# A change to a kernel

A Trainium2 kernel in raw Bass. Each change is traced through the code before it is run; then its result is given, and at the end why.

## The inputs

From the reference program:

~~~python
D_MODEL = 2048
BATCH = 1
SEQ = 256
DEPTH = 1
CHUNK = 64
N_MIXERS = 2
N_RWKV = (DEPTH + N_MIXERS - 1) // N_MIXERS
N_MAMBA = DEPTH // N_MIXERS
RWKV_HEAD = 64
RWKV_HEADS = D_MODEL // RWKV_HEAD
LORA_DECAY = 96
LORA_ICLR = 96
LORA_VALUE = 64
LORA_GATE = 256
GN_EPS = 64e-5
SSM_INNER = 2 * D_MODEL
SSM_HEAD = 64
SSM_HEADS = SSM_INNER // SSM_HEAD
SSM_GROUPS = 8
SSM_HPG = SSM_HEADS // SSM_GROUPS
SSM_STATE = 128
SSM_CONV = 4
SSM_BC = SSM_GROUPS * SSM_STATE
SSM_CONV_DIM = SSM_INNER + 2 * SSM_BC
SSM_PROJ = SSM_INNER + SSM_CONV_DIM + SSM_HEADS
FFN_HIDDEN = 5504
FFN_CONV = 3
RMS_EPS = 1e-6
N_MOD = 6
ATTN_WIDTH = D_MODEL // 2
HEAD_DIM = 64
N_Q_HEADS = ATTN_WIDTH // HEAD_DIM
N_KV_HEADS = 2
GROUP = N_Q_HEADS // N_KV_HEADS
KV_WIDTH = N_KV_HEADS * HEAD_DIM
WINDOW = 128
BLOCK = 128
RNN_WIDTH = D_MODEL - ATTN_WIDTH
RNN_HEAD_DIM = 128
N_RNN_HEADS = RNN_WIDTH // RNN_HEAD_DIM
MIX_WIDTH = ATTN_WIDTH + RNN_WIDTH
D_FF = 4 * D_MODEL
EPS = 1e-6
def setup_inputs(seed=0):
    out = dict(first_inputs(seed))
    for name, value in second_inputs(seed + 1).items():
        if name != "x":
            out[name + "_2"] = value
    return out
def setup_inputs(seed=0):
    import zlib
    import numpy as np
    out = dict(_drawn_inputs(seed))
    spreads = {}
    factors = {'rwkv_w1': 3.418,
     'rwkv_w2': 3.391,
     'rwkv_a0': 2.79,
     'rwkv_ln_b': 8.0,
     'ffn_conv_b': 8.0,
     'rnn_lb_logits_2': 8.0,
     'rnn_norm_gain_2': 2.827,
     'attn_sinks_2': 2.728,
     'attn_out_gain_2': 3.177}
    for name, (base, spread) in spreads.items():
        noise = np.random.default_rng([zlib.crc32(name.encode()), seed]).standard_normal(out[name].shape)
        drawn = base * np.exp(spread * noise) if base else spread * noise
        out[name] = jnp.asarray(drawn.astype(out[name].dtype))
    for name, factor in factors.items():
        out[name] = (out[name] * factor).astype(out[name].dtype)
    return out
~~~

## The kernel

This version passes the check below. Parts that the changes do not touch are left out, as marked.

~~~python
from contextlib import ExitStack
import numpy as np
import concourse.bass as bass
from concourse import mybir
ALU = mybir.AluOpType
ACT = mybir.ActivationFunctionType
AX = mybir.AxisListType.X
F32 = mybir.dt.float32
FR = mybir.dt.float32r
U32 = mybir.dt.uint32
P = 128
T = 256
# ... lines 13 to 15 left out
NF = FFN // P
PROJ = 5376
NP_ = PROJ // P
DFF = 8192
# ... lines 20 to 25 stand in the diff
    ("c", 16), ("ada_b", 96), ("ada_table", 96), ("norm_mix_pre", 16), ("norm_mix_post", 16),
    ("norm_ffn_pre", 16), ("norm_ffn_post", 16), ("rwkv_mu", 96), ("rwkv_w0", 16), ("rwkv_a0", 16),
    ("rwkv_k_k", 16), ("rwkv_k_a", 16), ("rwkv_r_k", 16), ("rwkv_ln_w", 16), ("rwkv_ln_b", 16),
    ("ffn_conv_w", 258), ("ffn_conv_b", 86), ("attn_out_gain_2", 8), ("rnn_lb_logits_2", 16),
# ... lines 30 to 32 left out
CST_FIELDS = [("ident", 128), ("ones", 128), ("blk", 128), ("gmask", 128), ("lmask", 384), ("istack", 64)]
def offsets(fields):
    at, out = 0, {}
# ... lines 36 to 39 left out
VOFF, NVEC = offsets(VEC_FIELDS)
COFF, NCST = offsets(CST_FIELDS)
# ... lines 42 to 47 left out
        self.sem, self.n = sem, len(names)
# ... lines 49 to 51 left out
def weave(*streams):
    streams = [x for x in streams if x is not None]
    while streams:
        for x in list(streams):
            if next(x, "end") == "end":
                streams.remove(x)
# ... lines 58 to 66 left out
def two_blocks(nc, A):
    ctx = ExitStack()
    with ctx:
        def sem(name):
            return ctx.enter_context(nc.semaphore("s_" + name))
        def sb(stack, name, shape, dt=F32):
            return stack.enter_context(nc.sbuf_tensor(name, shape, dt))
# ... lines 74 to 83 left out
        def plan_gemm(W, segments, k_tiles):
            groups = []
            for segs in segments:
                width = sum(n for _, n in segs) * P
                chunks = []
                for k in range(0, len(k_tiles), 4):
                    ks = k_tiles[k:k + 4]
                    parts, at = [], 0
                    for first, n in segs:
                        src = W[ks[0] * P:(ks[-1] + 1) * P, first * P:(first + n) * P].rearrange(
# ... lines 94 to 112 left out
        for a, b in thirds:
            segs = [[(i, min(2, b - i)), (NF + i, min(2, b - i))] for i in range(a, b, 2)]
            f1 = plan_gemm(A["ffn_w_in"][0], segs, list(range(ND)))
            g_f.append((f1, plan_gemm(A["ffn_w_out"][0], quads, list(range(a, b)))))
        segs = [[(i, min(4, NP_ - i))] for i in range(0, NP_, 4)]
        g_p = plan_gemm(A["w_in_2"][0], segs, list(range(ND)))
        g_o2 = plan_gemm(A["w_out_2"][0], quads, list(range(ND)))
        g_m = []
        for q in range(4):
            segs = [[(i, 4)] for i in range(16 * q, 16 * q + 16, 4)]
            f1 = plan_gemm(A["w_up_2"][0], segs, list(range(ND)))
            g_m.append((f1, plan_gemm(A["w_down_2"][0], quads, list(range(16 * q, 16 * q + 16)))))
        stream = []
        for piece in range(4):
# ... lines 127 to 134 stand in the diff
            stream += [c] + ([rest.pop(0)] if rest and n % 8 == 7 else [])
        end_f = len(stream)
        stream += flat(g_p)
        end_p = len(stream)
        stream += flat(g_o2)
        for f1, f2 in g_m:
            stream += flat(f1) + flat(f2)
        end_m = len(stream)
        place = {c["number"]: i for i, c in enumerate(stream) if c["kind"] == "w"}
        s_first, s_x0, s_l1 = sem("first"), sem("x0"), sem("l1")
        s_raw = [sem(f"raw{i}") for i in range(RAWN)]
        s_wh, s_wl, s_used, s_tile = sem("wh"), sem("wl"), sem("used"), sem("tile")
        s_evh, s_acc, s_ev = sem("evh"), sem("acc"), sem("ev")
        s_ada, s_adamm, s_mod = sem("ada"), sem("adamm"), sem("mod")
        s_bar = sem("bar")
        s_sc, s_bt, s_ga, s_gb = sem("sc"), sem("bt"), sem("ga"), sem("gb")
        s_sq, s_sqmm, s_ms, s_rt, s_rst = sem("sq"), sem("sqmm"), sem("ms"), sem("rt"), sem("rst")
        s_nm, s_h, s_pad, s_sh, s_mix, s_lora, s_lo = (
            sem("nm"), sem("h"), sem("pad"), sem("sh"), sem("mix"), sem("lora"), sem("lo"))
# ... lines 154 to 159 left out
        s_m64, s_lw0, s_lw1, s_z0 = sem("m64"), sem("lw0"), sem("lw1"), sem("z0")
# ... lines 161 to 163 left out
        aP = Steps(sem("aP"), "z a n nb bt0 bt1 g0 g1 g2 g3 bb bv".split())
        aA = Steps(sem("aA"), "kk sq s1 a1 pp pm cu kp0 rt bkt0 bkt1 uv1".split())
        aV = Steps(sem("aV"), "cum max rec ar1 kkn ar0 bk1 bk bo1 gm0 gm1 gm2 gm3 bo".split())
        aG = Steps(sem("aG"), "pm kp ka zu0 zu".split())
        zP = Steps(sem("zP"), "m1 v vb g".split())
        zA = Steps(sem("zA"), "sq rt ln".split())
        zV = Steps(sem("zV"), "mean var rec nrm add out".split())
# ... lines 171 to 191 left out
                        chunk_done[ch["number"]] = (s_tile, gm.base[g] + ch["width"] // P)
# ... lines 193 to 198 left out
        MOD = sb(ctx, "MOD", [P, 96])
        BT = sb(ctx, "BT", [P, 96])
        SC = sb(ctx, "SC", [P, 16])
# ... lines 202 to 204 left out
        STA = sb(ctx, "STA", [P, T])
        RST = sb(ctx, "RST", [P, T])
        MX = sb(ctx, "MX", [P, 4, T])
        XX = sb(ctx, "XX", [P, 3, T])
        R = sb(ctx, "R", [P, ND, T])
        pair_wt = ctx.enter_context(nc.psum_tensor("ps01", [P, 2, 512], F32))
        pair_q = ctx.enter_context(nc.psum_tensor("ps23", [P, 2, 512], F32))
        banks = [pair_wt[:, 0, :], pair_wt[:, 1, :], pair_q[:, 0, :], pair_q[:, 1, :]]
# ... lines 213 to 220 stand in the diff
            WL[tag] = sb(stack, f"WL{tag}", [P, WN, 2048], FR)
        st_a = ExitStack()
        HV = sb(st_a, "HV", [P, ND, T + 1])
        TH = sb(st_a, "TH", [96, T])
# ... lines 225 to 228 left out
        raw_ring(st_raw, "a")
# ... lines 230 to 236 left out
        weight_rings(st_r, "a")
        st_r.close()
        st_raw.close()
        st_s = ExitStack()
# ... lines 241 to 260 stand in the diff
        Y1s = [MX[:, 2 * q:2 * q + 2, :].rearrange("p i t -> p (i t)") for q in range(2)]
        Y2 = XX[:, 0:2, :].rearrange("p i t -> p (i t)")
        st_b = ExitStack()
        XB = sb(st_b, "XB", [P, ND, 2 * T], FR)
# ... lines 265 to 267 left out
        raw_ring(st_b, "b")
# ... lines 269 to 274 left out
        raw_ring(st_d, "c")
# ... lines 276 to 302 left out
        def vec(name, j=0, n=None):
            at, size = VOFF[name]
            return V[:, at + j:at + j + (size - j if n is None else n)]
        def cst(name):
            at, size = COFF[name]
            return C[:, at:at + size]
        ident, ones, blk = cst("ident"), cst("ones"), cst("blk")
        lmask, istack, gmask = cst("lmask"), cst("istack"), cst("gmask")
        cwo, cbo = VOFF["ffn_conv_w"][0], VOFF["ffn_conv_b"][0]
        def b2(x):
            return x[:, :].rearrange("p (i t) -> p i t", i=2)
# ... lines 314 to 341 left out
        def barrier(e, tally, counted=True):
            if counted:
                e.drain().then_inc(s_bar, 1)
            e.wait_ge(s_bar, 4 * tally.up("bar"))
# ... lines 346 to 377 left out
        nm_at = {"x": 0, "f": 16, "p": 32, "at": 48, "m": 56}
        xn_at = {"o": 0, "f2": 16, "o2": 32, "m2": 48}
        pn_at = {"f": 0, "p": 16, "m": 32}
# ... lines 381 to 387 stand in the diff
                  "bt1": (aA, "bkt1"), "g0": (aV, "gm0"), "g1": (aV, "gm1"), "g2": (aV, "gm2"), "g3": (aV, "gm3"),
                  "bb": (aV, "bo"), "bv": (aA, "uv1"), "m1": (zV, "mean"), "v": (zV, "var"), "vb": (zV, "nrm"),
                  "g": (zV, "out")}
        side_bank, side_before, read_by = {}, {}, []
# ... lines 392 to 403 stand in the diff
        def e_bank(b, name):
            return side_bank["e", b, name]
        head2 = blk[:, 0:128:64]
        Y_BANK, U_BANK = banks[4], banks[5]
# ... lines 408 to 418 left out
        levels = list(enumerate((128,) + LEVELS))
        G_USES = ([f"it{g}" for g in range(4)] + [f"d{g}" for g in range(4)] + ["L0_0", "L0_1"]
                  + [f"L{n}_{g}" for n in range(1, 8) for g in range(4)])
        def g_bank(name):
            return banks[6 + G_USES.index(name) % 2]
# ... lines 424 to 430 left out
        for k, (tiles, base) in enumerate(head_streams):
            for n, tile in enumerate(tiles):
                at_done[tile] = hA[k](n, "at")
        bkv = BK[:, :, :].rearrange("p (g c) (s n) -> p g (c s) n", c=2, s=2)
        QR, FR_, IR, GR = (PJ[:, 10 + 8 * n:18 + 8 * n, :] for n in range(4))
        de1 = DE[:, 1, :].rearrange("p (j t) -> p j t", j=8)
        f_uses = []
        for (a, a_end), (f1, f2) in zip(thirds, g_f):
# ... lines 439 to 465 stand in the diff
        def tensor_program(pe):
            tally = Tally()
            at = [0]
# ... lines 469 to 472 left out
            def walk_to(end):
                while at[0] < end:
                    item, tag = stream[at[0]], tag_of(at[0])
                    at[0] += 1
                    if item["kind"] == "ada" and item["kc"] == 7:
                        piece = item["piece"]
                        pe.wait_ge(s_ada, 16 * piece + 16)
                        take7()
                        for m in range(8):
                            mm = pe.matmul(banks[7][:, m:m + 1], ACC[tag][:, piece % 2, m * P:(m + 1) * P],
                                           ones[:, 0:1], start=True, stop=True)
                        mm.then_inc(s_adamm, 1)
# ... lines 485 to 495 left out
            def gemm(gm, acts, ready, limit):
                for g, chunks in enumerate(gm.groups):
                    nt = n_tiles(gm, g)
                    for ch in chunks:
# ... lines 500 to 502 left out
                        pe.wait_ge(s_wl, ch["number"] + 1)
                        for kk_, k in enumerate(ch["ks"]):
                            if g == 0:
                                pe.wait_ge(*ready(k))
                            for t in range(nt):
# ... lines 508 to 511 left out
                                bank = banks[i % 7]
# ... lines 513 to 520 left out
            def take(kind, b, name):
                before = side_before[kind, b, name]
                if before:
                    pe.wait_ge(*before)
                return side_bank[kind, b, name]
# ... lines 526 to 536 left out
            def side(r):
                b = r + 1 if r < 7 else None
                e = r - 2 if r > 1 else None
                if b is not None:
# ... lines 541 to 543 left out
                    bank = take("a", b, "z")
# ... lines 545 to 548 left out
                    bank = take("a", b, "a")
                    for i in range(2):
                        mm = pe.matmul(bank[:, i * T:(i + 1) * T], A2[:, i * P:(i + 1) * P], AL[:, :], start=True,
                                       stop=True)
                    mm.then_inc(aP.sem, 1)
                if e is not None:
                    pe.wait_ge(*sA(e, "y1"))
                    pe.matmul(take("e", e, "m1")[:, :], blk, Y1s[e % 2], start=True, stop=True).then_inc(zP.sem, 1)
                yield
                if b is not None:
                    pe.wait_ge(*aA(b, "sq"))
                    head_sums(take("a", b, "n"), kp[:, :]).then_inc(aP.sem, 1)
                yield
                if e is not None:
                    pe.wait_ge(*zA(e, "sq"))
                    head_sums(take("e", e, "v"), Y2).then_inc(zP.sem, 1)
                if b is not None:
# ... lines 566 to 571 stand in the diff
                    over_heads(take("e", e, "vb"), VS).then_inc(zP.sem, 1)
                yield
                if b is not None:
                    pe.wait_ge(*aV(b, "bk"))
                    for gg in range(2):
                        bank = take("a", b, f"bt{gg}")
                        for m in range(4):
                            mm = pe.transpose(bank[:, m * P:(m + 1) * P], BK[:, 4 * gg + m, :], ident)
                        mm.then_inc(aP.sem, 1)
                    yield
                    pe.wait_ge(*aV(b, "ar0"))
                    for gg in range(2):
                        bank = [take("a", b, f"g{2 * gg + h}") for h in range(2)]
                        for m in range(4):
                            for h in range(2):
                                o = slice(64 * h, 64 * h + 64)
                                mm = pe.matmul(bank[h][:, m * P:(m + 1) * P], BK[o, 4 * gg + m, :],
# ... lines 589 to 592 left out
                if e is not None:
                    pe.wait_ge(s_lw1, 16 * e + 16)
                    bank = take("e", e, "g")
# ... lines 596 to 600 left out
                if b is not None:
                    pe.wait_ge(*aV(b, "bo1"))
                    pe.matmul(take("a", b, "bb")[:, :], blk, BO[:, :], start=True, stop=True).then_inc(aP.sem, 1)
                    bank = take("a", b, "bv")
# ... lines 605 to 609 left out
            def stage_t(b):
                GM, QS = sets[b % 3]["GM"], QSS[b % 2]
                pe.wait_ge(*aV(b, "gm3"))
                if b:
                    pe.wait_ge(*tV(b - 1, "q5"))
                for lv in range(6):
                    if lv:
                        pe.wait_ge(*tV(b, f"t{lv - 1}"))
                    for m, u0 in QUADRANTS:
                        rows = slice(u0, u0 + 64)
                        mm = pe.matmul(pair_at(pair_wt, m, u0), GM[rows, gm_index(m, u0), 0:64],
                                       istack[rows, :] if lv == 0 else TS[rows, m, :], start=True, stop=True)
                    mm.then_inc(tP.sem, 1)
                    yield
                    pe.wait_ge(*tV(b, f"w{lv}"))
                    if lv:
                        pe.wait_ge(*tV(b, f"q{lv - 1}"))
                    if 0 < lv < 5:
                        for m, u0 in QUADRANTS:
                            rows = slice(u0, u0 + 64)
                            mm = pe.matmul(pair_at(pair_wt, m, u0), QS[rows, m, :], WS[rows, m, :], start=True,
                                           stop=True)
                        mm.then_inc(tP.sem, 1)
                    for m, u0 in QUADRANTS:
                        rows = slice(u0, u0 + 64)
                        mm = pe.matmul(pair_at(pair_q, m, u0), WS[rows, m, :],
                                       istack[rows, :] if lv == 0 else QS[rows, m, :], start=True, stop=True)
                    mm.then_inc(tP.sem, 1)
                    yield
            def stage_s(b):
# ... lines 640 to 723 left out
            def hgrn():
                def take(name):
                    before = g_before(name)
                    if before:
                        pe.wait_ge(*before)
                    return g_bank(name)
# ... lines 730 to 732 left out
                for g4 in range(4):
                    bank = take(f"it{g4}")
# ... lines 735 to 742 left out
                for g4 in range(4):
                    bank = take(f"d{g4}")
# ... lines 745 to 753 left out
                for li, h in levels:
# ... lines 755 to 758 left out
                    if li == 0:
                        ev = DE[:, 0, :].rearrange("p (b t) -> p b t", t=2 * h)
                        for g4 in range(2):
                            bank = take(f"L0_{g4}")
# ... lines 763 to 768 left out
                    else:
                        part = DE[:, li % 2, :].rearrange("p (g t) -> p g t", t=P)
                        for g4 in range(4):
                            bank = take(f"L{li}_{g4}")
# ... lines 773 to 781 left out
                for step in range(5):
                    if step < 4:
                        if step:
                            pe.wait_ge(*gA(0, f"sq{step - 1}"))
# ... lines 786 to 793 left out
                    if step:
                        pe.wait_ge(*gA(0, f"sq{step - 1}"))
                        if step > 1:
                            pe.wait_ge(*gV(0, f"rs{step - 2}"))
# ... lines 798 to 804 left out
            for j in range(ND):
                for which, lw, outs in ((0, LW1, [(0, 0, 96)]), (1, LA1, [(1, 0, 96)]),
# ... lines 807 to 810 left out
                    for b, o, m in outs:
                        mm = pe.matmul(banks[b][0:m, 0:T], lw[:, j, o:o + m], MX[:, i, :], start=(j == 0),
# ... lines 813 to 816 left out
            walk(2)
            for gm, which in ((g_r, "r"), (g_k, "k"), (g_v, "v")):
                gemm(gm, xa, lambda k, which=which: (s_xl, split_at[which] + k + 1), g_v.end)
            barrier(pe, tally)
# ... lines 821 to 826 stand in the diff
            rms("o", ND)
            rms("f", ND)
            done = 0
            for f1, f2 in g_f:
# ... lines 831 to 838 left out
            for n in range(2):
                mm = pe.transpose(banks[1][:, n * P:(n + 1) * P], PJ[:, 9, n * P:(n + 1) * P], ident)
# ... lines 841 to 856 left out
        def scalar_program(act):
            tally = Tally()
            at = [0]
            def walk(number):
                while at[0] <= place[number]:
                    i = at[0]
                    item = stream[i]
                    at[0] += 1
                    if item["kind"] == "w":
                        n, size, tag = item["number"], item["size"], tag_of(i)
# ... lines 867 to 873 stand in the diff
                    u = xx_at[stage] + j
                    act.wait_ge(*ready(j))
                    if u >= 3:
                        act.wait_ge(*xx_done[u - 3])
                    act.activation(XX[:, u % 3, :], src, ACT.Square).then_inc(s_sq, 1)
                act.wait_ge(s_ms, rms_no[stage] + 1)
                act.activation(STA[:, :], STA[:, :], ACT.Sqrt).then_inc(s_rt, 1)
            def gemm(gm, limit, evac, hook=None):
                for g, chunks in enumerate(gm.groups):
                    for ci, ch in enumerate(chunks):
                        walk(min(ch["number"] + 2, limit - 1))
# ... lines 885 to 887 left out
            def evac_to(dst):
                def evac(gm, g):
                    for t in range(n_tiles(gm, g)):
                        i = gm.base[g] + t
                        act.wait_ge(s_tile, i + 1)
                        act.activation(dst(gm, g, t), banks[i % 7][:, 0:T], ACT.Copy).then_inc(s_evh, 1)
# ... lines 894 to 901 left out
            def mix_hook(which):
                def hook(ci, ch):
                    act.wait_ge(*chunk_done[ch["number"]])
# ... lines 905 to 920 left out
            def side(r):
# ... lines 922 to 993 left out
            def stage_s(b):
                for c in range(4):
                    u0 = 64 if c % 2 == 0 else 0
                    u1 = u0 + 64
                    yield
                    act.wait_ge(*sP(b, f"u{c}"))
                    act.activation(RS[u0:u1, :, :], U_BANK[u0:u1, 0:256].rearrange(
                        "p (m n) -> p m n", m=4), ACT.Copy).then_inc(sA.sem, 1)
                    yield
                    yield
                act.wait_ge(*sP(b, "y3"))
                if b > 1:
                    act.wait_ge(*zV(b - 2, "out"))
                act.activation(Y1s[b % 2], Y_BANK[:, :], ACT.Copy).then_inc(sA.sem, 1)
                yield
# ... lines 1009 to 1198 left out
            for f1, f2 in g_m:
                for g, chunks in enumerate(f1.groups):
                    for ch in chunks:
                        walk(min(ch["number"] + 2, lim - 1))
                    for t in range(4):
# ... lines 1204 to 1207 left out
                        act.activation(UM[:, u, :], banks[i % 7][:, 0:T], ACT.Copy).then_inc(s_evh, 1)
# ... lines 1209 to 1217 left out
        def vector_program(dve):
            tally = Tally()
            at = [0]
            unread = []
            def ada_finish():
                while unread:
                    piece = unread.pop(0)
# ... lines 1225 to 1234 stand in the diff
                    if item["kind"] == "w":
                        n, size = item["number"], item["size"]
                        dve.wait_ge(s_wh, n + 1)
                        dve.tensor_tensor(WL[tag][:, n % WN, 0:size], RAW[tag][:, slot, 0:size],
# ... lines 1239 to 1257 stand in the diff
                walk_to(place[number] + 1)
            def rms(stage, n):
                ada_finish()
                dve.wait_ge(s_sqmm, sq_at[stage] + n_sq[stage])
                dve.tensor_scalar(STA[:, :], banks[7][:, 0:T], 1.0 / n, 1e-6, ALU.mult, ALU.add).then_inc(s_ms, 1)
                dve.wait_ge(s_rt, rms_no[stage] + 1)
                dve.reciprocal(RST[:, :], STA[:, :]).then_inc(s_rst, 1)
                dve.wait_ge(s_rst, rms_no[stage] + 1)
            def gemm(gm, limit, evac, hook=None):
                for g, chunks in enumerate(gm.groups):
                    for ci, ch in enumerate(chunks):
                        walk(min(ch["number"] + 2, limit - 1))
# ... lines 1270 to 1272 left out
            def evac_to(dst):
                def evac(gm, g):
                    for t in range(n_tiles(gm, g)):
                        i, d = gm.base[g] + t, dst(gm, g, t)
                        dve.wait_ge(s_evh, tally.up("evh"))
                        dve.tensor_tensor(d, banks[i % 7][:, T:2 * T], d, ALU.add).then_inc(s_ev, 1)
                return evac
            def accumulate(gm, g):
                for t in range(n_tiles(gm, g)):
                    i, d = gm.base[g] + t, to_r(gm, g, t)
                    dve.wait_ge(s_tile, i + 1)
                    dve.tensor_tensor(d, banks[i % 7][:, 0:T], d, ALU.add).then_inc(s_acc, 1)
                    dve.wait_ge(s_acc, tally.up("acc"))
                    dve.tensor_tensor(d, banks[i % 7][:, T:2 * T], d, ALU.add).then_inc(s_ev, 1)
            def mixed(stage, n, j, which, xu):
# ... lines 1288 to 1291 left out
                dve.scalar_tensor_tensor(out=MX[:, u % 4, :], in0=XX[:, xu % 3, :], scalar=V[:, col:col + 1],
                                         in1=HV[:, j, 1:T + 1], op0=ALU.mult, op1=ALU.add).then_inc(s_mix, 1)
# ... lines 1294 to 1308 left out
            def residual(stage, gain, mod, n_mod=0):
# ... lines 1310 to 1317 left out
                for j in range(ND):
# ... lines 1319 to 1327 left out
                    dve.scalar_tensor_tensor(out=X[:, j, :], in0=MX[:, u % 4, :], scalar=GB[:, j:j + 1],
                                             in1=X[:, j, :], op0=ALU.mult, op1=ALU.add).then_inc(s_xn, 1)
            def prenorm(stage, dst, walk_at=None):
# ... lines 1331 to 1333 left out
                def lo(j):
                    dve.wait_ge(s_xh, split_at[stage] + j + 1)
                    dve.tensor_tensor(dst(j)[:, T:2 * T], MX[:, (mx_at[stage] + j) % 4, :],
                                      dst(j)[:, 0:T].bitcast(F32), ALU.subtract).then_inc(s_xl, 1)
                for j in range(ND + 2):
# ... lines 1339 to 1344 left out
                    if j > 1:
                        lo(j - 2)
            def split_all(stage, dst):
                for j in range(ND):
                    dve.wait_ge(s_xh, split_at[stage] + j + 1)
                    dve.tensor_tensor(dst(j)[:, T:2 * T], R[:, j, :], dst(j)[:, 0:T].bitcast(F32),
                                      ALU.subtract).then_inc(s_xl, 1)
            def side(r):
# ... lines 1353 to 1355 left out
                if e is not None:
                    y, k0 = Y1s[e % 2], 2 * e
                    dve.wait_ge(*zP(e, "m1"))
                    dve.scalar_tensor_tensor(out=y, in0=e_bank(e, "m1")[:, :], scalar=-1.0 / 64, in1=y, op0=ALU.mult,
                                             op1=ALU.add).then_inc(zV.sem, 1)
                if b is not None:
# ... lines 1362 to 1369 stand in the diff
                if b is not None:
                    dve.wait_ge(*aA(b, "rt"))
                    dve.reciprocal(NS[:, :], NS[:, :]).then_inc(aV.sem, 1)
                if e is not None:
                    dve.wait_ge(*zP(e, "v"))
                    dve.tensor_scalar(VS[:, :], e_bank(e, "v")[:, 0:8], 1.0 / 64, 64e-5, ALU.mult,
                                      ALU.add).then_inc(zV.sem, 1)
                if b is not None:
# ... lines 1378 to 1384 left out
                    dve.tensor_tensor(AR[:, :, 64:128], R[:, j0:j0 + 2, :].rearrange("p i (c t) -> p (i c) t", c=4),
                                      b8(pp), ALU.mult).then_inc(aV.sem, 1)
                yield
                if b is not None:
                    dve.wait_ge(*aP(b, "nb"))
                    dve.tensor_tensor(kk[:, :], kk[:, :], a_bank(b, "nb")[:, :], ALU.mult).then_inc(aV.sem, 1)
# ... lines 1391 to 1396 stand in the diff
                    dve.wait_ge(*aV(b, "kkn"))
                    dve.scalar_tensor_tensor(out=AR[:, :, 0:64], in0=b8(kk), scalar=-1.0, in1=b8(pm), op0=ALU.mult,
                                             op1=ALU.mult).then_inc(aV.sem, 1)
# ... lines 1400 to 1403 left out
                    dve.tensor_tensor(bkv[:, :, 1:3, :], halves(sig), halves(cum), ALU.mult).then_inc(aV.sem, 1)
                    dve.wait_ge(*aG(b, "kp"))
                    dve.tensor_tensor(bkv[:, :, 0:4:3, :], halves(kp), halves(cum), ALU.mult).then_inc(aV.sem, 1)
                if e is not None:
                    dve.wait_ge(*zP(e, "vb"))
                    dve.tensor_tensor(y, y, e_bank(e, "vb")[:, :], ALU.mult).then_inc(zV.sem, 1)
                yield
                if e is not None:
                    dve.wait_ge(*zA(e, "ln"))
                    dve.tensor_tensor(y, y, sets[e % 3]["BO"][:, :], ALU.add).then_inc(zV.sem, 1)
                if b is not None:
                    if e is not None:
                        dve.wait_ge(*zV(e, "add"))
# ... lines 1417 to 1420 left out
                    d.then_inc(aV.sem, 1)
                    yield
                    for gg in range(2):
                        yield
                        for h in range(2):
                            dve.wait_ge(*aP(b, f"g{2 * gg + h}"))
                            dve.tensor_tensor(GM[:, 8 * gg + h:8 * gg + 8:2, :], b4(a_bank(b, f"g{2 * gg + h}")),
                                              gmask[:, None, :].to_broadcast([P, 4, 128]), ALU.mult).then_inc(aV.sem, 1)
                yield
                if e is not None:
                    dve.wait_ge(*zP(e, "g"))
                    dve.wait_ge(*zV(e, "add"))
                    dve.tensor_tensor(R[:, k0:k0 + 2, :], b2(e_bank(e, "g")), b2(y), ALU.mult).then_inc(zV.sem, 1)
# ... lines 1434 to 1438 left out
            def stage_t(b):
                QS = QSS[b % 2]
                wide = istack[:, None, None, :].to_broadcast([P, 2, 4, 64])
                for lv in range(6):
                    yield
                    mask = lmask[:, None, None, 64 * lv:64 * lv + 64].to_broadcast([P, 2, 4, 64])
                    dve.wait_ge(*tP(b, f"w{lv}"))
                    dve.tensor_tensor(two4(WS), pair_all(pair_wt), mask, ALU.mult).then_inc(tV.sem, 1)
                    if lv == 0:
                        dve.wait_ge(*tV(b, "w0"))
                        dve.tensor_tensor(two4(TS), two4(WS), wide, ALU.add).then_inc(tV.sem, 1)
                    yield
                    if 0 < lv < 5:
                        dve.wait_ge(*tP(b, f"t{lv}"))
                        dve.tensor_tensor(two4(TS), pair_all(pair_wt), two4(TS), ALU.add).then_inc(tV.sem, 1)
                    dve.wait_ge(*tP(b, f"q{lv}"))
                    if lv == 0 and b > 1:
                        dve.wait_ge(*sP(b - 2, "y3"))
                    dve.tensor_tensor(two4(QS), pair_all(pair_q), two4(QS) if lv else wide,
                                      ALU.add).then_inc(tV.sem, 1)
                yield
            def stage_s(b):
                s, j0 = sets[b % 3], 2 * b
                UV, BO = s["UV"], s["BO"]
                sv = U_BANK[:, 0:128].rearrange("p (i n) -> p i n", i=2)
                for c in range(4):
                    par, cp = c % 2, c // 2
                    u0 = 64 if par == 0 else 0
                    u1 = u0 + 64
                    yield
                    yield
                    dve.wait_ge(*sP(b, f"t{c}"))
                    dve.tensor_copy(UV[u0:u1, cp:4:2, par, :], U_BANK[u0:u1, 256:512].rearrange(
                        "p (i n) -> p i n", i=2)).then_inc(sV.sem, 1)
                    yield
                    if c < 3:
                        dec = s["DC"][:, c:8:4, None].to_broadcast([P, 2, 64])
                        dm = s["DM"][:, c:8:4, :, None].to_broadcast([P, 2, 2, 64])
                        dve.wait_ge(*sP(b, f"s{c}"))
                        if c:
                            dve.wait_ge(*sV(b, f"st{c - 1}"))
                            dve.tensor_tensor(STT[:, :, :], sv, ST[:, :, :], ALU.add).then_inc(sV.sem, 1)
                        else:
                            dve.tensor_copy(STT[:, :, :], sv).then_inc(sV.sem, 1)
                        dve.wait_ge(*sP(b, f"y{c}"))
                        dve.wait_ge(*sV(b, f"stt{c}"))
                        dve.tensor_tensor(SD[:, :, :].rearrange("p i (h n) -> p i h n", h=2),
                                          STT[:, :, None, :].to_broadcast([P, 2, 2, 64]), dm,
# ... lines 1487 to 1492 stand in the diff
                for n, tile in enumerate(tiles):
                    for hp in range(2):
                        hq, s = 2 * tile + hp, base + hp
# ... lines 1496 to 1500 left out
                        dve.scalar_tensor_tensor(out=SS[:, s, 0:128], in0=bank[:, 0:128], scalar=0.125,
                                                 in1=BI[:, hq, 128:256], op0=ALU.mult, op1=ALU.add)
                        dve.scalar_tensor_tensor(out=SS[:, s, 128:384], in0=bank[:, 128:384], scalar=0.125,
                                                 in1=BI[:, hq, :], op0=ALU.mult,
                                                 op1=ALU.add).then_inc(hV[k].sem, 1)
# ... lines 1506 to 1514 left out
                        dve.tensor_tensor(sm[:, 6:8], sm[:, 2:4], sm[:, 4:6], ALU.add).then_inc(hV[k].sem, 1)
# ... lines 1516 to 1522 left out
            def hgrn():
# ... lines 1524 to 1529 left out
                dve.tensor_tensor(LB[:, :, 3], LB[:, :, 1], LB[:, :, 2], ALU.add).then_inc(gV.sem, 1)
# ... lines 1531 to 1566 left out
                def prepare(li, h):
                    nb = 8 * T // (2 * h)
# ... lines 1569 to 1620 left out
            dve.tensor_tensor(BT[:, :], vec("ada_b"), vec("ada_table"), ALU.add).then_inc(s_bt, 1)
# ... lines 1622 to 1627 left out
            dve.wait_ge(s_mod, 4)
            dve.tensor_scalar(GA[:, :], MOD[:, 16:32], 1.0, None, ALU.add).then_inc(s_ga, 1)
# ... lines 1630 to 1650 left out
            gemm(g_k, g_v.end, evac_to(to_k), mix_hook("v"))
            gemm(g_v, g_v.end, evac_to(to_v))
            ada_finish()
            barrier(dve, tally)
# ... lines 1655 to 1661 stand in the diff
            gemm(g_o, lim, evac_to(to_r))
            residual("o", vec("norm_mix_post"), MOD[:, 32:48], 6)
            dve.wait_ge(s_mod, 10)
            dve.tensor_scalar(GA[:, :], MOD[:, 64:80], 1.0, None, ALU.add).then_inc(s_ga, 1)
# ... lines 1666 to 1669 left out
            for f1, f2 in g_f:
                for g, chunks in enumerate(f1.groups):
                    for ch in chunks:
                        walk(min(ch["number"] + 2, lim - 1))
                    i0, nt = f_uses[group]
                    group += 1
                    for t in range(2 * nt):
                        i, u = f1.base[g] + t, (n_ut + t) % 4
                        dve.wait_ge(s_evh, tally.up("evh"))
                        dve.tensor_tensor(UT[:, u, 2:T + 2], banks[i % 7][:, T:2 * T], UT[:, u, 2:T + 2],
                                          ALU.add).then_inc(s_ev, 1)
                    for t in range(2 * nt):
# ... lines 1682 to 1685 left out
                        dve.scalar_tensor_tensor(out=y, in0=UT[:, u, 1:T + 1],
                                                 scalar=V[:, cwo + 86 + tile:cwo + 86 + tile + 1], in1=y,
                                                 op0=ALU.mult, op1=ALU.add).then_inc(s_cv1, 1)
                        dve.wait_ge(s_cv1, n_ut + t + 1)
                        dve.scalar_tensor_tensor(out=y, in0=UT[:, u, 0:T], scalar=V[:, cwo + tile:cwo + tile + 1],
                                                 in1=y, op0=ALU.mult, op1=ALU.add).then_inc(s_cv2, 1)
# ... lines 1692 to 1744 left out
        def gpsimd_program(pool):
# ... lines 1746 to 1757 left out
            def load_g(b):
                src = A["rwkv_g2"][0, :, 256 * b:256 * b + 256].rearrange("(i p) n -> p i n", p=P)
                pool.dma_start(G2[:, :, :], src).then_inc(s_lw1, 16)
# ... lines 1761 to 1767 left out
            def side(r):
                b = r + 1 if r < 7 else None
                e = r - 2 if r > 1 else None
                if b is not None:
                    j0, UV = 2 * b, sets[b % 3]["UV"]
                    if b < 7:
                        pool.wait_ge(*aP(b, "a"))
                        load_wa(b + 1)
                    pool.wait_ge(*aV(b, "cum"))
                    pool.tensor_tensor(pm[:, :], cum[:, :], sig[:, :], ALU.subtract).then_inc(aG.sem, 1)
                    pool.wait_ge(*aA(b, "kp0"))
                    pool.tensor_tensor(b2(kp), K[:, j0:j0 + 2, :], b2(kp), ALU.mult).then_inc(aG.sem, 1)
                    pool.wait_ge(*aV(b, "kkn"))
                    pool.tensor_tensor(sig[:, :], kk[:, :], a_[:, :], ALU.mult).then_inc(aG.sem, 1)
                    if b > 2:
                        pool.wait_ge(*sP(b - 3, "y3"))
                    pool.wait_ge(*aG(b, "ka"))
                    pool.memset(UV[64:128, :, 0, :], 0.0).then_inc(aG.sem, 1)
                    pool.wait_ge(*aG(b, "zu0"))
                    pool.memset(UV[0:64, :, 1, :], 0.0).then_inc(aG.sem, 1)
                if e is not None and e < 7:
                    pool.wait_ge(*zP(e, "g"))
                    load_g(e + 1)
            pool.dma_start(LW1[:, :, :], A["rwkv_w1"][0].rearrange("(j p) n -> p j n", p=P)).then_inc(s_l1, 16)
            pool.dma_start(LA1[:, :, :], A["rwkv_a1"][0].rearrange("(j p) n -> p j n", p=P)).then_inc(s_l1, 16)
            pool.dma_start(LG1[:, :, :], A["rwkv_g1"][0].rearrange("(j p) n -> p j n", p=P)).then_inc(s_l1, 16)
            pool.memset(HV[:, :, 0:1], 0.0).then_inc(s_pad, 1)
            pool.wait_ge(s_pad, 1)
            for j in range(ND):
                shifted("lora", j)
            barrier(pool, tally)
            for stage in ("r", "k", "v"):
# ... lines 1800 to 1806 stand in the diff
                side(r)
            barrier(pool, tally)
            pool.memset(UT[:, :, 0:2], 0.0).then_inc(s_utz, 1)
            residual("o")
# ... lines 1811 to 1813 left out
            pool.dma_start(BI[:, :, :], A["alibi"]).then_inc(s_bi, 16)
# ... lines 1815 to 1818 left out
            pool.dma_start(MK[:, :, :], A["hmask"]).then_inc(s_mk, 16)
            pool.dma_start(M128[:, :], A["m128"]).then_inc(s_mk, 16)
# ... lines 1821 to 1830 left out
def constants():
# ... lines 1832 to 1837 left out
        at, n = COFF[name]
# ... lines 1839 to 1854 left out
    m64 = np.ones((P, 512), f)
# ... lines 1856 to 1883 left out
def kernel(**inputs):
# ... lines 1885 to 1888 left out
    A = {n: nc.dram_tensor(f"in_{n}", a.shape, mybir.dt.from_np(a.dtype), kind="ExternalInput").ap()
         for n, a in arrays.items()}
    A["out"] = nc.dram_tensor("out_x", (P, ND, T), F32, kind="ExternalOutput").ap()
# ... lines 1892 to 1895 left out
~~~

## The check

Each version is built for the chip and then run in the instruction-level simulator with its race detector on. The run must end, and the outputs must be finite and agree with the reference within bounds. A version can fail by a data race, a semaphore race, a deadlock, NaN or inf, wrong values, a read of memory that it has not written, or a refusal by the build. The simulator fills memory that was never written with NaN and refuses most reads of bytes that still belong to an earlier tile.

## Change 1, to the kernel above

~~~diff
--- before.py
+++ after.py
@@ -20,6 +20,7 @@
 NU = DFF // P
 KAPPA = float(np.exp(-0.5))
 RAWN = 4
+DEPTH = {"a": 4, "s": 2, "b": 4, "c": 4, "d": 4}
 WN = 3
 LEVELS = (64, 32, 16, 8, 4, 2, 1)
 VEC_FIELDS = [
@@ -127,8 +128,10 @@
             stream += plan_ada(piece)
         rest = [x for piece in range(4, 12) for x in plan_ada(piece)]
         for n, c in enumerate(flat(g_r) + flat(g_k) + flat(g_v)):
-            stream += [c] + ([rest.pop(0)] if n % 6 != 5 else [])
+            stream += [c] + ([rest.pop(0)] if n % 6 == 5 else [])
         end_r = len(stream)
+        stream += [rest.pop(0) for _ in range(32)]
+        end_s = len(stream)
         for n, c in enumerate(flat(g_o)):
             stream += [c] + ([rest.pop(0)] if n % 2 else [])
         for n, c in enumerate([c for f1, f2 in g_f for c in flat(f1) + flat(f2)]):
@@ -213,8 +216,8 @@
         banks += [ctx.enter_context(nc.psum_tensor(f"ps{i}", [P, 512], F32)) for i in range(4, 8)]
         RAW, ACC, WH, WL = {}, {}, {}, {}
         def raw_ring(stack, tag):
-            RAW[tag] = sb(stack, f"RAW{tag}", [P, RAWN, 2048])
-            if tag in "ab":
+            RAW[tag] = sb(stack, f"RAW{tag}", [P, DEPTH[tag], 2048])
+            if tag in "asb":
                 ACC[tag] = sb(stack, f"ACC{tag}", [P, 2, 1024])
         def weight_rings(stack, tag):
             WH[tag] = sb(stack, f"WH{tag}", [P, WN, 2048], FR)
@@ -241,20 +244,21 @@
         W2 = sb(st_s, "W2", [96, 256])
         A2 = sb(st_s, "A2", [96, 256])
         G2 = sb(st_s, "G2", [P, 2, 256])
-        M64 = sb(st_s, "M64", [P, 512])
+        M64 = XX[:, 2, :]
         sig, cum, pm, pp, a_, kk, kp = [sb(st_s, f"b{i}", [P, 512]) for i in range(7)]
         BK = sb(st_s, "BK", [P, 8, 128])
         TS = sb(st_s, "TS", [P, 8, 64])
         WS = sb(st_s, "WS", [P, 8, 64])
         QSS = [sb(st_s, f"QS{q}", [P, 8, 64]) for q in range(2)]
         ST = sb(st_s, "ST", [P, 2, 64])
-        STT = sb(st_s, "STT", [P, 2, 64])
+        STT = STA[:, 128:256].rearrange("p (i n) -> p i n", i=2)
         SD = sb(st_s, "SD", [P, 2, 128])
         NS = sb(st_s, "NS", [P, 8])
         VS = sb(st_s, "VS", [P, 8])
         sets = [{n: sb(st_s, f"{n}{q}", shape) for n, shape in (
             ("AR", [P, 8, 128]), ("GM", [P, 16, 128]), ("BKT", [P, 8, 128]), ("UV", [P, 4, 2, 128]),
             ("BO", [P, 512]), ("DM", [P, 8, 2]), ("DC", [P, 8]))} for q in range(3)]
+        raw_ring(st_s, "s")
         st_s.close()
         st_a.close()
         RS = RST[:, :].rearrange("p (m n) -> p m n", m=4)
@@ -381,7 +385,7 @@
         rm_at = {"o": 0, "f2": 11, "o2": 22, "m2": 33}
         pm_at = {"o": 0, "f2": 5, "o2": 10, "m2": 15}
         cols_of = {"r": 0, "k": 1, "v": 2}
-        ROUND = [("a", "z"), ("a", "a"), ("e", "m1"), ("a", "n"), ("e", "v"), ("a", "nb"), ("e", "vb"), ("a", "bt0"),
+        ROUND = [("a", "z"), ("a", "a"), ("e", "m1"), ("a", "n"), ("e", "v"), ("a", "nb"), ("p", "w"), ("e", "vb"), ("a", "bt0"),
                  ("a", "bt1"), ("a", "g0"), ("a", "g1"), ("a", "g2"), ("a", "g3"), ("e", "g"), ("a", "bb"),
                  ("a", "bv")]
         READER = {"z": (aA, "s1"), "a": (aA, "a1"), "n": (aV, "max"), "nb": (aV, "kkn"), "bt0": (aA, "bkt0"),
@@ -392,12 +396,16 @@
         for r in range(-1, 10):
             for kind, name in ROUND:
                 b = r + 1 if kind == "a" else r - 2
-                if 0 <= b < 8:
+                if kind == "p" and r in (2, 4, 6, 8):
+                    side_bank[kind, r, name] = banks[6 + len(read_by) % 2]
+                    side_before[kind, r, name] = read_by[len(read_by) - 2]
+                    read_by.append((s_mod, 5 + r // 2))
+                elif kind != "p" and 0 <= b < 8:
                     u = len(read_by)
                     key = (kind, b, name)
                     side_bank[key] = banks[6 + u % 2]
                     side_before[key] = read_by[u - 2] if u > 1 else None
-                    steps, step = READER["g" if kind == "e" and name == "g" else name]
+                    steps, step = READER[name]
                     read_by.append(steps(b, step))
         def a_bank(b, name):
             return side_bank["a", b, name]
@@ -439,27 +447,30 @@
             for g, chunks in enumerate(f1.groups):
                 i0 = a + 2 * g
                 f_uses.append((i0, min(2, a_end - i0)))
-        ring_of = [("a", 0, end_r, 0), ("b", end_r, end_f, 3), ("c", end_f, end_p, 4), ("d", end_p, end_m, 6)]
+        ring_of = [("a", 0, end_r, 0), ("s", end_r, end_s, 2), ("b", end_s, end_f, 3), ("c", end_f, end_p, 4),
+                   ("d", end_p, end_m, 6)]
         def tag_of(i):
             return next(tag for tag, lo, hi, _ in ring_of if lo <= i < hi)
-        landed, seen = [], [0] * RAWN
-        for i, item in enumerate(stream):
-            seen[i % RAWN] += 16 * len(item["parts"])
-            landed.append((s_raw[i % RAWN], seen[i % RAWN]))
+        slot_of, landed, seen = [], [], [0] * RAWN
+        for tag, lo, hi, _ in ring_of:
+            for i in range(lo, hi):
+                slot = (i - lo) % DEPTH[tag]
+                slot_of.append(slot)
+                seen[slot] += 16 * len(stream[i]["parts"])
+                landed.append((s_raw[slot], seen[slot]))
         def sync_program(sp):
-            for i, item in enumerate(stream):
-                slot = i % RAWN
-                for tag, lo, hi, bar in ring_of:
-                    if i == lo and bar:
-                        sp.wait_ge(s_bar, 4 * bar)
-                if i >= RAWN:
-                    old = stream[i - RAWN]
-                    if old["kind"] == "ada":
-                        sp.wait_ge(s_ada, 2 * old["number"] + 2)
-                    else:
-                        sp.wait_ge(s_wl, old["number"] + 1)
-                for dst, src in item["parts"]:
-                    sp.dma_start(dst(RAW[tag_of(i)], slot), src).then_inc(s_raw[slot], 16)
+            for tag, lo, hi, bar in ring_of:
+                if bar:
+                    sp.wait_ge(s_bar, 4 * bar)
+                for i in range(lo, hi):
+                    if i >= lo + DEPTH[tag]:
+                        old = stream[i - DEPTH[tag]]
+                        if old["kind"] == "ada":
+                            sp.wait_ge(s_ada, 2 * old["number"] + 2)
+                        else:
+                            sp.wait_ge(s_wl, old["number"] + 1)
+                    for dst, src in stream[i]["parts"]:
+                        sp.dma_start(dst(RAW[tag], slot_of[i]), src).then_inc(s_raw[slot_of[i]], 16)
             sp.wait_ge(s_xn, 64)
             sp.dma_start(A["out"], X[:, :, :]).then_inc(s_out, 16)
             sp.wait_ge(s_out, 16)
@@ -566,6 +577,14 @@
                     pe.wait_ge(*aV(b, "rec"))
                     over_heads(take("a", b, "nb"), NS).then_inc(aP.sem, 1)
                 yield
+                if r in (2, 4, 6, 8):
+                    piece = 4 + r // 2
+                    bank = take("p", r, "w")
+                    pe.wait_ge(s_ada, 16 * piece + 16)
+                    for m in range(8):
+                        mm = pe.matmul(bank[:, m:m + 1], ACC["s"][:, piece % 2, m * P:(m + 1) * P], ones[:, 0:1],
+                                       start=True, stop=True)
+                    mm.then_inc(s_adamm, 1)
                 yield
                 if e is not None:
                     pe.wait_ge(*zV(e, "rec"))
@@ -821,6 +840,7 @@
             weave(side(-1))
             for r in range(10):
                 weave(stage_t(r) if r < 8 else None, stage_s(r - 1) if 0 < r < 9 else None, side(r))
+            at[0] = end_s
             barrier(pe, tally)
             lim = g_f[-1][1].end
             gemm(g_o, xb, lambda k: (s_xl, split_at["o"] + k + 1), lim)
@@ -867,7 +887,7 @@
                         act.wait_ge(*landed[i])
                         if n >= WN:
                             act.wait_ge(*chunk_done[n - WN])
-                        act.activation(WH[tag][:, n % WN, 0:size], RAW[tag][:, i % RAWN, 0:size],
+                        act.activation(WH[tag][:, n % WN, 0:size], RAW[tag][:, slot_of[i], 0:size],
                                        ACT.Copy).then_inc(s_wh, 1)
             def rms(stage, tiles, ready):
                 for j, src in enumerate(tiles):
@@ -1225,10 +1245,24 @@
                     dve.wait_ge(s_adamm, piece + 1)
                     dve.tensor_tensor(MOD[:, 8 * piece:8 * piece + 8], banks[7][:, 0:8],
                                       BT[:, 8 * piece:8 * piece + 8], ALU.add).then_inc(s_mod, 1)
+            def ada_half(i, k):
+                tag, piece, kc = tag_of(i), stream[i]["piece"], stream[i]["kc"]
+                acc = ACC[tag][:, piece % 2, :]
+                j = 2 * kc + k
+                src = RAW[tag][:, slot_of[i], k * 1024:(k + 1) * 1024]
+                dve.wait_ge(*landed[i])
+                if j:
+                    dve.wait_ge(s_ada, 16 * piece + j)
+                    dve.scalar_tensor_tensor(out=acc, in0=src, scalar=SC[:, j:j + 1], in1=acc, op0=ALU.mult,
+                                             op1=ALU.add).then_inc(s_ada, 1)
+                else:
+                    if piece > 1:
+                        dve.wait_ge(s_adamm, piece - 1)
+                    dve.tensor_scalar(acc, src, SC[:, j:j + 1], None, ALU.mult).then_inc(s_ada, 1)
             def walk_to(end):
                 while at[0] < end:
                     i = at[0]
-                    item, slot, tag = stream[i], i % RAWN, tag_of(i)
+                    item, slot, tag = stream[i], slot_of[i], tag_of(i)
                     at[0] += 1
                     if i % 2:
                         ada_finish()
@@ -1239,19 +1273,8 @@
                                           WH[tag][:, n % WN, 0:size].bitcast(F32), ALU.subtract).then_inc(s_wl, 1)
                     else:
                         piece, kc = item["piece"], item["kc"]
-                        acc = ACC[tag][:, piece % 2, :]
-                        dve.wait_ge(*landed[i])
                         for k in range(2):
-                            j = 2 * kc + k
-                            src = RAW[tag][:, slot, k * 1024:(k + 1) * 1024]
-                            if j:
-                                dve.wait_ge(s_ada, 16 * piece + j)
-                                dve.scalar_tensor_tensor(out=acc, in0=src, scalar=SC[:, j:j + 1], in1=acc,
-                                                         op0=ALU.mult, op1=ALU.add).then_inc(s_ada, 1)
-                            else:
-                                if piece > 1:
-                                    dve.wait_ge(s_adamm, piece - 1)
-                                dve.tensor_scalar(acc, src, SC[:, j:j + 1], None, ALU.mult).then_inc(s_ada, 1)
+                            ada_half(i, k)
                         if kc == 7:
                             unread.append(piece)
             def walk(number):
@@ -1362,8 +1385,9 @@
                     s, j0 = sets[b % 3], 2 * b
                     AR, GM, BO, DM, DC = s["AR"], s["GM"], s["BO"], s["DM"], s["DC"]
                     dve.wait_ge(*aA(b, "s1"))
-                    dve.tensor_tensor_scan(cum[:, :], M64[:, :], sig[:, :], 0.0, ALU.mult,
-                                           ALU.add).then_inc(aV.sem, 1)
+                    for i in range(2):
+                        d = dve.tensor_tensor_scan(b2(cum)[:, i, :], M64, b2(sig)[:, i, :], 0.0, ALU.mult, ALU.add)
+                    d.then_inc(aV.sem, 1)
                     dve.wait_ge(*aP(b, "n"))
                     dve.tensor_scalar(NS[:, :], a_bank(b, "n")[:, 0:8], 1e-24, None, ALU.max).then_inc(aV.sem, 1)
                 yield
@@ -1391,6 +1415,11 @@
                 if e is not None:
                     dve.wait_ge(*zA(e, "rt"))
                     dve.reciprocal(VS[:, :], VS[:, :]).then_inc(zV.sem, 1)
+                if r in (2, 4, 6, 8):
+                    piece = 4 + r // 2
+                    dve.wait_ge(s_adamm, piece + 1)
+                    dve.tensor_tensor(MOD[:, 8 * piece:8 * piece + 8], side_bank["p", r, "w"][:, 0:8],
+                                      BT[:, 8 * piece:8 * piece + 8], ALU.add).then_inc(s_mod, 1)
                 yield
                 if b is not None:
                     dve.wait_ge(*aA(b, "pm"))
@@ -1487,6 +1516,14 @@
                                           ALU.mult).then_inc(sV.sem, 1)
                         if c < 2:
                             dve.tensor_tensor(ST[:, :, :], STT[:, :, :], dec, ALU.mult).then_inc(sV.sem, 1)
+            def ada_round(r):
+                yield
+                for m in range(4):
+                    for k in range(2):
+                        ada_half(end_r + 4 * r + m, k)
+                        yield
+                        if m + k < 4:
+                            yield
             def heads(k):
                 tiles, base = head_streams[k]
                 bank = banks[2 * k]
@@ -1655,7 +1692,9 @@
             dve.wait_ge(s_m64, 16)
             weave(side(-1))
             for r in range(10):
-                weave(stage_t(r) if r < 8 else None, stage_s(r - 1) if 0 < r < 9 else None, side(r))
+                weave(stage_t(r) if r < 8 else None, stage_s(r - 1) if 0 < r < 9 else None, side(r),
+                      ada_round(r) if r < 8 else None)
+            at[0] = end_s
             barrier(dve, tally)
             lim = g_f[-1][1].end
             split_all("o", xb)
@@ -1800,7 +1839,7 @@
                 for j in range(ND):
                     shifted(stage, j)
             barrier(pool, tally)
-            pool.dma_start(M64[:, :], A["m64"]).then_inc(s_m64, 16)
+            pool.dma_start(M64, A["m64"][:, 0:T]).then_inc(s_m64, 16)
             load_wa(0)
             load_g(0)
             for r in range(-1, 10):
~~~

### Trace

1. The diff, hunk by hunk.
 - `DEPTH` is a per-ring slot count: 2 for the new ring "s", 4 elsewhere.
 - Stream: the ada pop beside g_r/g_k/g_v goes from `n % 6 != 5` to `n % 6 == 5`. 32 ada items follow `end_r`, up to `end_s`.
 - `raw_ring`: depth comes from `DEPTH`, and ACC now exists for "a", "s" and "b".
 - `M64` becomes `XX[:, 2, :]` (256 wide), `STT` becomes `STA[:, 128:256]`, and RAWs/ACCs are placed in `st_s`.
 - ROUND gains ("p","w"), with bank, predecessor and reader on s_mod.
 - `ring_of`, `slot_of`, `landed` and `sync_program` are rewritten per ring.
 - PE `side` gets eight matmuls on rounds 2, 4, 6, 8, and `at[0] = end_s`.
 - ACT reads RAW through `slot_of`.
 - DVE: `ada_half`, scan in two halves, MOD add in `side`, `ada_round`, and `at[0] = end_s`.
 - Pool: the M64 load is cut to T columns.

2. Stream counts. A full chunk has four k tiles by four column tiles, 4 * 512 = 2048 columns, matching a RAW slot. With 16 k tiles and 16 output tiles, each of g_r, g_k, g_v has 4 * 4 = 16 chunks, 48 in all. The lines building g_r are left out, but old and new counts agree with 48: the old rule popped 40 items, and the new one pops 8, plus 32. A piece has kc 0..7, two s_ada increments per item. Pieces 0..3 fill indices 0..31. The loop adds 48 + 8, so `end_r` = 88 and `end_s` = 120. Ring "s" holds pieces 5, 6, 7, 8 and piece 4 lies in ring "a".

3. Where do piece 4's items stand? Pops occur at n = 5, 11, 17, 23, 29, 35, 41, 47. For n = 47 the expression is `[c] + [rest.pop(0)]`: the last g_v weight sits at 86 and piece 4, kc 7 at 87. In the old rule n = 47 gave 47 % 6 = 5 and no pop, so ring "a" ended with a weight. It now ends with an ada item.

4. Does the vector engine consume index 87? Its gemm calls `walk(min(ch["number"] + 2, limit - 1))`, and g_v is called with `g_v.end` as limit. The largest number is the last g_v weight, with `place` 86. `walk` is `walk_to(place[number] + 1)`, which is `walk_to(87)`, and the loop `while at[0] < end` finishes after index 86. Thus `at[0]` = 87 with item 87 untouched.

5. Could a later line pick it up? After `gemm(g_v, g_v.end, evac_to(to_v))` come `ada_finish()`, `barrier(dve, tally)`, `dve.wait_ge(s_m64, 16)` and the weaves. `ada_finish` only drains `unread`, and piece 4 is appended only on `kc == 7`, which is item 87. The unseen tail of gemm fits the hook and evac calls, and g_v has no hook. `ada_round` starts at `end_r + 4 * r`, 88. `at[0] = end_s` jumps to 120. No printed line visits 87.

6. Semaphore values. Pieces 0..3 give 64. Piece 4 gives items kc 0..6, 14 increments, so s_ada = 78 at the barrier instead of 80. s_adamm and s_mod stand at 4, since the tensor matmuls for piece 4 would need s_ada 80.

7. Round 0 on the vector engine. `ada_half(88, 0)`: piece 5, kc 0, j = 0; it waits for landed and for `s_adamm` >= 4, which the four first pieces satisfy. It increments s_ada to 79. `ada_half(88, 1)`: j = 1, `dve.wait_ge(s_ada, 16 * piece + j)` = 81. Only the vector engine's own ada instructions increment s_ada, in order, and every further one sits behind this wait. 79 never becomes 81.

8. Could the tensor engine stop earlier? Its walk helper is left out, so whether it visits 87 before the barrier cannot be read. If it did, it would wait for s_ada 80 while the vector engine waits at the second counted barrier for the tensor engine: also a hang. Either way the run does not go on.

9. Ring "s" slots. Item 88 uses slot 0, 89 slot 1, 90 slot 0 again after `s_ada` >= `2 * old["number"] + 2`. `landed` carries cumulative counts per slot across rings, so its targets are consistent. Ring "s" starts only after barrier 2, so it does not overwrite ring "a" storage early.

10. Side banks. ROUND has nb, p, vb, and the tensor program issues them in that order on either side of two yields. For r = 2 the piece is 5 and its MOD add would bring s_mod to 6, equal to `5 + r // 2`, provided piece 4 had been finished. That premise is the broken one. Replacing `READER["g" if ...]` by `READER[name]` gives the same entry.

11. M64 and the scan. `Y2` uses XX slots 0 and 1, M64 slot 2. The load is after the Pool's barrier and the scan after `s_m64`. Splitting at column 256 should agree if the mask has a zero at each 64-column start; the constant's lines are left out. Both halves are SBUF operands, and the increment is on the second. Vector instructions are a strict FIFO, so the second completes last.

12. STT on STA columns 128..255: in this phase no printed rms runs, and the first later use is `rms("o", ...)` after a barrier. New SBUF use is 16 KiB of RAWs and 8 KiB of ACCs less 2.5 KiB; the total cannot be formed from the printed sizes. A refusal for space stays open, without evidence.

13. Ranking. The orphan item at 87 is certain on every schedule: s_ada stays two short and the vector engine stops in the first round of the recurrence, with the other engines waiting on it. Nothing traced before that point races or reads unwritten bytes. The forecast is a hang.

Verdict before the run: it deadlocks (chance of passing: 4 in 100).

### Result

The version failed with a data race.

~~~text
RaceCondition: Single-core race (core 0)
WRITE(NS) without proper synchronization with prior op WRITE(RAWa) that updates s_raw3 to 352, but this WRITE only waited on s_raw3 >= 336. The prior op is SDMA packets on HWDGE queue of SP (qSPDynamicHW) engines 0,1,2,3,4,5,6,7,8,9,10,11,12,13,14,15 (#87 on engine 0).
Prior Instruction I-223 :  SP DMACopy wait:S[s_wl]>=45 out=[dt.float32@RAWa_set+6144:[[8192, 128], [1024, 2], [1, 1024]]] in=[dt.float32@in_ada_w_set+22024192:[[12288, 128], [1572864, 2], [1, 1024]]] queue=qSPDynamicHW mode=Copy oob_is_err=True cce_op=AluOpType.bypass single_packet=False ant_dge_precooked=True  update:S[s_raw3]+=16
Current Instruction I-5785 : DVE TensorScalarPtr wait:S[s_aP]>=3 out=[dt.float32@NS_set:[[8, 128], [1, 8]]] in=[dt.float32@ps6_set:[[512, 128], [1, 8]], 0.000000000000000000000001] op0=AluOpType.max reverse0=False op1=AluOpType.bypass reverse1=False apply_transpose=False is_tensor_scalar_addr=False is_scalar_tensor_tensor=False is_tensor_tensor_scan=False negate_second_output=False  update:S[s_aV]++1
~~~

## Trying a fix

Steps 3 to 5 found it: index 87 is piece 4, kc 7, behind the last weight. Its DMA takes slot 3 of RAWa and raises s_raw3 to 352; the vector engine waited only to 336, for index 83, and then writes NS over those bytes.

~~~diff
--- before.py
+++ after.py
@@ -129,5 +129,5 @@
         rest = [x for piece in range(4, 12) for x in plan_ada(piece)]
         for n, c in enumerate(flat(g_r) + flat(g_k) + flat(g_v)):
-            stream += [c] + ([rest.pop(0)] if n % 6 == 5 else [])
+            stream += ([rest.pop(0)] if n % 6 == 5 else []) + [c]
         end_r = len(stream)
         stream += [rest.pop(0) for _ in range(32)]
~~~

Index 86 becomes piece 4, kc 7 and index 87 the last g_v weight, so walks to place[47] take both. s_ada reaches 80, s_mod 5, and piece 5 continues from there. The original stream also ended with a kc 7 item before that weight, at even and odd indices. Counts and space do not change. The left-out tensor walk, and faults of the new rounds hidden by this stop, are the remaining risk. Chance of passing: 84 in 100.

The patched version passed the check.

The run confirms that the check passes once ring "a" ends in a weight; it was not run on a chip. The patch cures the fault, adds no wait and gives up no part of the change: eight `ada` items merely move ahead of their weights. The text before the patch says "the vector engine waited only to 336, for index 83". That item is a weight: the scalar engine waited on `landed[83]`, and the vector engine was ordered behind it by `s_wh`.

## Why change 1 failed

A buffer may pass to new tensors only after each DMA into it is known to have landed. The rule comes from the message and the Trainium skill's page on DMA: only the full completion count shows that data has landed. `barrier` counts four engine drains and no landing of the sync engine's DMAs.

Before the change the pops at `n % 6 != 5` ended at n = 46, so a weight closed the ring, and the scalar engine's wait on `landed[i]`, ahead of the barrier, covered it. A late landing could overwrite `NS` on a chip. The orphan's DMA is issued well ahead, so that is possible, not certain. The same orphan leaves `s_ada` short, which would hang a chip (not run).

The trace in hindsight. Steps 3 to 5 found the orphan item 87 correctly, and steps 6 and 7 counted the hang correctly: 78, then 79, against a wait for 81. That hang is a second consequence, which the run did not reach; the patched version lacks it.

The gap is in step 9. Its barrier does hold back the issue of the ring "s" DMAs, but "it does not overwrite ring "a" storage early" looked only at those DMAs. The step never asked who waits for the landing of item 87 before the storage goes to `st_s` tensors. Step 13 then claimed "Nothing traced before that point races".

The printed code showed otherwise: `st_raw.close()` precedes `st_s = ExitStack()`, and `dve.wait_ge(*landed[i])` sits in the skipped item. `weave(side(-1))`, with its write of `NS`, runs before round 0, so the race is met before the wait for 81.

Step 8's branch, a tensor engine stuck before the barrier, did not occur: the instruction that the checker stopped at comes after that barrier and waits on the tensor engine's work in `side(-1)`.

To carry over. When a change alters which item ends a DMA ring whose storage is reused, check that the full landing count of every item, the last included, is waited for ahead of the reuse. An item no one consumes can leave both an unordered DMA write and short counts.
